# A change to a kernel

A Trainium2 kernel in raw Bass. Each change is traced through the code before it is run; then its result is given, and at the end why.

## The inputs

From the reference program:

~~~python
D_MODEL = 1024
BATCH = 1
SEQ = 512
DEPTH = 2
GRID_W = 64
NA_HEADS = 4
NA_HEAD_DIM = 64
NA_KH = 8
NA_KW = 16
NA_QB = 16
MLA_HEADS = 4
MLA_Q_LORA = 256
MLA_KV_LORA = 128
MLA_NOPE = 64
MLA_ROPE = 32
MLA_V = 64
GQA_HEADS = 8
GQA_KV_HEADS = 2
GQA_HEAD_DIM = 64
N_BRANCHES = 3
FFN_HIDDEN = -(-8 * D_MODEL // (3 * 256)) * 256
Q_BLOCK = 128
ROPE_THETA = 10000.0
AXIAL_THETA = 10000.0
NORM_EPS = 1e-6
N_MOD = 6
DEPTH_2 = 1
CHUNK = 64
EPS = 1e-6
D_A = D_MODEL
CONV_A = 3
D_B = D_MODEL
LRU_HEADS = 16
LRU_BW = D_B // LRU_HEADS
CONV_B = 4
LRU_C = 8.0
D_C = D_MODEL
RWKV_HEAD = 64
RWKV_HEADS = D_C // RWKV_HEAD
R_W = 64
R_A = 64
R_V = 32
R_G = 128
LNX_EPS = RWKV_HEAD * 1e-5
D_FF = 4 * D_MODEL
N_BRANCH = 3
COLS_A = 3 * D_A
COLS_B = 2 * D_B
COLS_GATE = N_BRANCH * D_MODEL
COLS_C = 3 * D_C + R_W + R_A + R_G
N_IN = COLS_A + COLS_B + COLS_GATE + COLS_C
_drawn_inputs = setup_inputs
def setup_inputs(seed=0):
    out = dict(first_inputs(seed))
    for name, value in second_inputs(seed + 1).items():
        if name != "x":
            out[name + "_2"] = value
    return out
def setup_inputs(seed=0):
    import zlib
    import numpy as np
    out = dict(_drawn_inputs(seed))
    spreads = {}
    factors = {'norm_mix_g': 5.019,
     'na_rpb': 4.078,
     'mla_q_norm_g': 8.0,
     'mla_kv_norm_g': 7.279,
     'gqa_q_norm_g': 8.0,
     'gqa_k_norm_g': 8.0,
     'merge_b_2': 8.0,
     'lru_conv_b_2': 8.0,
     'lru_ba_2': 172.362,
     'lru_bi_2': 64.0,
     'rwkv_w2_2': 8.0,
     'rwkv_a0_2': 5.005,
     'rwkv_a2_2': 4.858,
     'rwkv_lnx_g_2': 4.56,
     'rwkv_lnx_b_2': 33.58}
    for name, (base, spread) in spreads.items():
        noise = np.random.default_rng([zlib.crc32(name.encode()), seed]).standard_normal(out[name].shape)
        drawn = base * np.exp(spread * noise) if base else spread * noise
        out[name] = __import__('jax').numpy.asarray(drawn.astype(out[name].dtype))
    for name, factor in factors.items():
        out[name] = (out[name] * factor).astype(out[name].dtype)
    return out
~~~

## The kernel

This version passes the check below. Parts that the changes do not touch are left out, as marked.

~~~python
from contextlib import ExitStack, contextmanager
import numpy as np
import concourse.bass as bass
from concourse import mybir
ALU = mybir.AluOpType
ACT = mybir.ActivationFunctionType
AX_X = mybir.AxisListType.X
F32 = mybir.dt.float32
F32R = mybir.dt.float32r
P = 128
S = 512
D = 1024
KD = D // P
DEPTH = 2
GRID = 64
SKEW = 127 + GRID - 1
FFN = 2816
KF = FFN // P
NMOD = 6
EPS = 1e-6
RING = 4
AHEAD = 2
T_IN, T_MLA, T_MERGE, T_OUT, T_GU, T_DOWN = 0, 16, 20, 20 + 4 * KD, 20 + 5 * KD, 20 + 5 * KD + 2 * KF
T_LAYER = T_DOWN + 3 * KD
T_B2 = DEPTH * T_LAYER
T_M, T_SMALL = 12, 4
T_OUT2 = T_B2 + 2 + T_M * KD
T_MLP = T_OUT2 + KD
T_USED = T_MLP + 64
T_TOTAL = -(-T_USED // RING) * RING
FILL_IN = (14, 8, 10, 15, 6, 7, 9, 11, 12, 13)
IN_ORDER = (4, 5, 0, 1, 2, 3) + FILL_IN
NA, GQA, MLA, STEPS_ATT = 0, 8, 24, 32
FIRST = 6
def att_products():
    prods, slots = [], []
    def slot(tile, col=0, cols=1024):
        slots.append((tile, col, cols))
    def add(kind, n, steps, last=True):
        prods.append((kind, n, steps, len(slots) - 1, last))
    def gate(kind, g, m):
        slot(T_MERGE + 4 * m + g)
# ... lines 43 to 50 left out
    for m in range(KD):
        if m < len(small):
            kind, tile, col, cols, steps = small[m]
# ... lines 54 to 69 left out
PRODS, SLOTS = att_products()
PIDX = {(kind, n): p for p, (kind, n, _, _, _) in enumerate(PRODS)}
# ... lines 72 to 74 left out
def fills(s):
    return (4, 3, 3) if s < GQA else (3, 2, 1) if s < MLA - 1 else (2, 1, 1) if s < MLA else (5, 3, 4)
def ends():
    out, at = [], []
# ... lines 79 to 82 left out
    done = 0
# ... lines 84 to 92 left out
COMPACT = {10: (0, 2), 6: (8, 1), 7: (8, 1), 11: (12, 2), 12: (20, 2), 13: (28, 2)}
ROOT_OF = {14: 1, 8: 2, 10: 3, 6: 3, 7: 3, 11: 4, 12: 4, 13: 4}
ROOT_LAST = {14, 8, 7, 13}
R_LAYER = 6
TURNS = ((0, 0, 4), (1, 1, 5), (2, 2, 15), (3, 0, 8), (4, 1, 16))
TURN_AT = {4: (2,), 20: (3, 4)}
PARTS = sum(not last for *_, last in PRODS)
G_OUT = len(SLOTS)
G_GU, G_DOWN = G_OUT + KD, G_OUT + KD + 2 * KF
G_LAYER = G_DOWN + 3 * KD
G_B2 = DEPTH * G_LAYER
G_OUT2 = G_B2 + 2 + T_M * KD
G_MLP = G_OUT2 + KD
G_USED = G_MLP + 64
P_OUT = len(PRODS)
P_GU = P_OUT + KD
P_DOWN = P_GU + 2 * KF
P_LAYER = P_DOWN + KD
P_B2 = DEPTH * P_LAYER
# ... lines 112 to 117 stand in the diff
    l, n = divmod(g, G_LAYER)
    if n >= G_OUT:
        return T_LAYER * l + T_OUT + n - G_OUT, 0, 1024
    tile, col, cols = SLOTS[n]
    return T_LAYER * l + tile, col, cols
C_BANK, C_UNIT = 6, 2
CH = 4
RATE = 0.6065306597126334
LNX_EPS = 64e-5
LEVELS = 6
(W_MUK, W_MUV, W_MUR, W_W0, W_A0, W_KK, W_KA, W_RK, W_LG, W_LB, W_CB, W_CW, W_BA, W_BI, W_AP, W_CA, W_MB
# ... lines 129 to 131 left out
W_X = 34
# ... lines 133 to 136 left out
RW_BANK = {"LT": 2, "L": 4, "GB": 6, "MT": 2, "GK": 4, "X": 2, "T": 4, "TT": 6}
ACC, SC, PT, OB, SUM = 0, 2, 4, 6, 7
SH_M, SC_M, G_M, SH_F, SC_F, G_F = (KD * i for i in range(NMOD))
V_MIX, V_FFN, V_CQ, V_CKV, V_GQ, V_GK, V_LAYER = 0, 8, 16, 18, 19, 20, 21
HALF_SWAP = list(range(16, 32)) + list(range(16))
class Count:
    def __init__(self, const=0, terms=()):
        self.const, self.terms = const, tuple(terms)
    def __add__(self, n):
        return Count(self.const + n, self.terms)
    def __sub__(self, n):
        return self + -n
    def at(self, var, coef):
        return Count(self.const, self.terms + ((var, coef),))
    def half(self):
        assert all(c % 2 == 0 for _, c in self.terms)
        return Count(self.const // 2, ((v, c // 2) for v, c in self.terms))
    def mod(self, n):
        assert all(c % n == 0 for _, c in self.terms)
        return self.const % n
    def value(self):
        out = self.const
        for v, c in self.terms:
            out = v * c + out
        return out
class Steps:
    def __init__(self, eng, sem, per_loop, passed):
        self.passed = passed
        self.eng, self.sem, self.at, self.per_loop = eng, sem, Count(0), per_loop
    def __call__(self, ins):
        ins.then_inc(self.sem, 1)
        self.at = self.at + 1
    def sync(self):
        self.eng.wait_ge(self.sem, self.at.value())
    @contextmanager
    def loop(self, name, n, start=0):
        per = self.per_loop.get(name, 0)
        self.eng.sem_inc(self.passed, 1)
        with self.eng.Fori(start, n) as i:
            before = self.at
            self.at = Count(before.const - start * per, before.terms).at(i, per)
            base = self.at.const
            yield i
# ... lines 180 to 186 stand in the diff
    return mm(out, w_lo, r_hi, start=False, stop=last)
def build(nc, x, c, weights, ada_b, vec1, rpb, vec2_in, vecx_in, tables1, out):
    dram_bias = nc.dram_tensor("bias_rows", (DEPTH * 4 * 15, 127), F32, kind="Internal")
    dram_toeplitz = nc.dram_tensor("bias_toeplitz", (DEPTH * 4, GRID, 15, SKEW), F32, kind="Internal")
    with ExitStack() as ctx:
        def sb(name, shape, dt=F32, into=None):
            return (into or ctx).enter_context(nc.sbuf_tensor(name, shape, dt))
        def sem(name):
            return ctx.enter_context(nc.semaphore(name))
        ps = ctx.enter_context(nc.psum_tensor("ps", [P, 8, S], F32))
        xT = sb("xT", [P, KD, S])
        hR = sb("hR", [P, 2, KD, S], F32R)
        raw = sb("raw", [P, RING, 1024])
        wR = sb("wR", [P, RING, 2, 1024], F32R)
        ident = sb("ident", [P, P])
        ones = sb("ones", [P, P])
        blk = sb("blk", [P, P])
        epsb = sb("epsb", [P, 4])
        sq = sb("sq", [P, 2, S])
        work = sb("work", [P, 4, S])
        vecx = sb("vecx", [P, W_X])
        lm = sb("lm", [P, NMOD * KD])
        gs = sb("gs", [P, 2, KD])
        rt, rs, tmp, hf = (work[:, i, :] for i in range(4))
        region = ExitStack()
        with region:
            mod = sb("mod", [P, DEPTH * NMOD * KD], into=region)
            adab = sb("adab", [P, DEPTH * NMOD * KD], into=region)
            vl = sb("vl", [P, DEPTH * V_LAYER], into=region)
            lvec = sb("lv", [P, V_LAYER], into=region)
# ... lines 217 to 222 stand in the diff
                    pj = sb("pj", [P, 17, S], into=r2)
                    vt = sb("vt", [P, 3, 4, P], into=r2)
# ... lines 225 to 231 stand in the diff
                    rinv = sb("rinv", [P, 4], into=r2)
                    rq = sb("rq", [P, 36], into=r2)
                    with ExitStack() as r3:
                        bias = sb("bias", [P, 4, 14, GRID], into=r3)
                    with ExitStack() as r3:
                        mgacc = sb("mgacc", [P, KD, S], into=r3)
                with ExitStack() as r2:
                    mg = sb("mg", [P, 2, KD, S], F32R, into=r2)
            with ExitStack() as r:
                act_f = sb("act_f", [P, 2, KF, S], F32R, into=r)
# ... lines 242 to 250 stand in the diff
            with ExitStack() as r2:
                vec2 = sb("vec2", [P, KD, W_M], into=r2)
                half2 = sb("half2", [P, KD, W_M], into=r2)
                lev = sb("lev", [P, LEVELS + 4, P], into=r2)
                k1 = sb("k1", [P, KD], into=r2)
                sp = sb("sp", [P, 8, KD], into=r2)
                xaR = sb("xaR", [P, 2, S], F32R, into=r2)
                xgR = sb("xgR", [P, 2, S], F32R, into=r2)
                uR = sb("uR", [P, 2, S], F32R, into=r2)
                shf = sb("shf", [P, 2, S + 4], into=r2)
                kB, vB, rB, aB, gB, kkB, bnB, yB = (sb(n, [P, S], into=r2) for n in
                                                          ("kB", "vB", "rB", "aB", "gB", "kkB", "bnB", "yB"))
                dB, e1, e2 = (sb(n, [P, CH, P + 1], into=r2) for n in ("dB", "e1", "e2"))
                msum = dB[:].rearrange("p a n -> p (a n)")[:, 0:S]
                mid = sb("mid", [P, CH], into=r2)
                sg2 = sb("sg2", [P, 3, S], into=r2)
                mats = {n: sb("rw_" + n, [P, 2, CH, P], into=r2) for n in ("LT", "T", "TT", "X", "MT", "GB", "GK")}
# ... lines 268 to 281 left out
        s_in = sem("s_in")
        s_rows = sem("s_rows")
        s_pad = sem("s_pad")
        s_bias = sem("s_bias")
        raw_ready = [sem(f"raw_ready{i}") for i in range(RING)]
        hi_ready = [sem(f"hi_ready{i}") for i in range(RING)]
        tile_ready = sem("tile_ready")
        tile_used = sem("tile_used")
        ada_used = sem("ada_used")
        cs_tanh = sem("cs_tanh")
        s_c = sem("s_c")
        bank_free = [sem("bank_free0"), sem("bank_free1")]
# ... lines 294 to 301 left out
        scores_ready, max_ready, probs_ready = sem("scores_ready"), sem("max_ready"), sem("probs_ready")
        pv_done, o_used = sem("pv_done"), sem("o_used")
        ot_ready, ot_used = sem("ot_ready"), sem("ot_used")
        mg_ready = sem("mg_ready")
        up_tanh = sem("up_tanh")
        act_ready = sem("act_ready")
        vec_done, act_done = sem("vec_done"), sem("act_done")
        fin_ready = sem("fin_ready")
        acc_ready = sem("acc_ready")
        s_out = sem("s_out")
# ... lines 312 to 359 stand in the diff
            A = nc.scalar.activation
            done = Steps(act, act_done, {}, passed)
            act.wait_ge(s_pad, 1)
            act.dma_start(rows[:, 48:79], rpb).then_inc(s_rows, 16)
# ... lines 364 to 376 stand in the diff
            def root(q, r, width, eps=0):
                act.wait_ge(sq_used, (q + (1 + C_UNIT)).value())
                act.wait_ge(root_used, (r + 1).value())
                A(rt, ps[:, SUM, :], ACT.Sqrt, bias=epsb[:, eps:eps + 1], scale=1.0 / width).then_inc(root_ready, 1)
            def norm(q, r, p):
                for k in range(KD):
                    evacuated(act, p + k)
                    square(xT[:, k, :], q + k)
                root(q + (KD - 1), r, D)
            act.wait_ge(s_pad, 2)
            act.wait_ge(vec_done, 3)
# ... lines 388 to 397 stand in the diff
                        act.wait_ge(tile_used, TI + slot + 1)
                    else:
                        act.wait_ge(part_ready, PARTS * l + sum(not x[4] for x in PRODS[:p + 1]))
                def turn(j):
                    _, tile, _ = TURNS[j]
                    act.wait_ge(vt_turned, 5 * l + j + 1)
                    if 64 * l + 16 * (j // 3) > 0:
                        act.wait_ge(pv_done, 64 * l + 16 * (j // 3))
                    A(vt[:, tile].rearrange("p a n -> p (a n)"), ps[:, PT + j % 2, :], ACT.Copy).then_inc(vt_copied, 1)
                def evacuate(p):
                    kind, n = PRODS[p][:2]
                    bank = ACC + (PR + p) % 2
                    src, freed = ps[:, bank, :], bank_free[(PR + p) % 2]
# ... lines 411 to 413 left out
                    if kind == "in":
                        if n in NORMS:
                            square(src, Count(Q + KD + NORMS[n]))
                        gain = {10: V_GQ, 11: V_GQ, 12: V_GQ, 13: V_GQ, 6: V_CQ, 7: V_CQ + 1}.get(n)
                        scale = 0.125 if n in (0, 1) else 1.0 if gain is None else lvec[:, gain:gain + 1]
                        A(pj[:, n, :], src, ACT.Copy, scale=scale).then_inc(freed, 1)
                    elif kind == "q":
                        A(pj[0:96, n, :], ps[0:96, bank, :], ACT.Copy).then_inc(freed, 1)
                    elif kind == "k":
                        A(pj[0:64, 4 + n, :], ps[0:64, bank, :], ACT.Copy).then_inc(freed, 1)
                    elif kind == "v":
                        A(pj[:, (8, 16)[n], :], src, ACT.Copy).then_inc(freed, 1)
                    else:
# ... lines 427 to 430 left out
                        A(sg[:, j % 2, :], src, ACT.Tanh, scale=0.5).then_inc(freed, 1)
                def roots(t):
# ... lines 433 to 436 left out
                    act.wait_ge(sq_used, q + 1 + C_UNIT)
                    act.wait_ge(root_used, r + 1)
                    if t == 7:
                        A(rt[:, 0:8], ps[:, SUM, 0:8], ACT.Sqrt, bias=epsb[:, 0:1], scale=1.0 / 64)
                        A(rt[:, 8:12], ps[:, SUM, 8:12], ACT.Sqrt, bias=epsb[:, 0:1], scale=1.0 / 256).then_inc(root_ready, 1)
                    else:
                        A(rt[:, 12:36], ps[:, SUM, 12:36], ACT.Sqrt, bias=epsb[:, 0:1], scale=1.0 / 64).then_inc(root_ready, 1)
# ... lines 444 to 447 left out
                for s in range(STEPS_ATT + 1):
                    U = 64 * l + 2 * s
                    if s > 0:
                        for h in range(2):
# ... lines 452 to 454 left out
                            A(pT[:, h].rearrange("p a n -> p (a n)"), ps[:, PT + h, :], ACT.Copy).then_inc(p_copied, 1)
                    if s == STEPS_ATT:
                        break
                    for h in range(2):
# ... lines 459 to 463 left out
                        scale = (1.0 if s < GQA else
                                 rq[:, (0, 12, 20, 28)[(s - GQA) // 4] + 2 * b + h:][:, 0:1] if s < MLA else rq[:, 8 + b:9 + b])
                        n = 2 * (s % 2) + h
                        A(prob[:, h, :], ps[:, SC + h, :], ACT.Exp, bias=nmax[:, h:h + 1], scale=scale,
                          accum_out=rsum[:, n:n + 1]).then_inc(probs_ready, 1)
# ... lines 469 to 479 left out
                with done.loop("gu", KF // 2) as i:
                    for j in range(2):
                        act.wait_ge(act_ready, Count(j - 2 + C_UNIT + 1 + KF * l).at(i, 2).value())
                        act.wait_ge(tile_used, Count(TI + G_GU + 2 * j + 1).at(i, 4).value())
                        A(tg[:, j, :], ps[:, ACC, :], ACT.Tanh, scale=0.5).then_inc(up_tanh, 1)
# ... lines 485 to 490 left out
            for dst, src in ((vec2, vec2_in), (lev, tables1["levels"])):
                act.dma_start(dst[:], src).then_inc(s_in2, 16)
            act.wait_ge(sp_abs, 1)
            A(sp[:, 1, :], sp[:, 0, :], ACT.Exp, scale=-1.0).then_inc(sp_exp, 1)
            act.wait_ge(sp_w, 1)
            A(sp[:, 3, :], sp[:, 2, :], ACT.Ln).then_inc(sp_ln, 1)
            def bank_to(dst, p, t=None, func=ACT.Copy, **kw):
                if t is not None:
                    act.wait_ge(tile_used, (t + 1).value())
                A(dst, ps[:, ACC + p.mod(2), :], func, **kw).then_inc(bank_free[p.mod(2)], 1)
# ... lines 501 to 503 left out
            A(kB[0:64, :], kB[0:64, :], ACT.Tanh).then_inc(xw_tanh, 1)
            act.wait_ge(xw_ready, 2)
            A(vB[:], vB[:], ACT.Tanh, scale=0.5).then_inc(xw_tanh, 1)
            act.wait_ge(xin_ready, 2)
            act.wait_ge(vec2_ready, 1)
            with done.loop("m", KD) as m:
                Pm, Tm = Count(P_B2 + 2).at(m, P_M), Count(G_B2 + 2).at(m, T_M)
                PARTS0 = PARTS * DEPTH
                def part(n):
# ... lines 513 to 530 left out
                A(e1[:], dB[:], ACT.Exp, scale=-1.0).then_inc(e_ready, 1)
                A(e2[:], dB[:], ACT.Exp).then_inc(e_ready, 1)
# ... lines 533 to 536 left out
                A(sg2[:, 2, :], sg2[:, 0, :], ACT.Exp).then_inc(lru_ex, 1)
                A(yB[:], sg2[:, 0, :], ACT.Tanh, scale=-1.0).then_inc(lru_ex, 1)
                bank_to(msum, Pm + 9, Tm + 5)
                act.wait_ge(lq_ready, Count(1).at(m, 1).value())
                A(yB[:], yB[:], ACT.Sqrt).then_inc(lmul_ready, 1)
# ... lines 542 to 546 left out
                for j, dst in enumerate((vtok, btok, ktok)):
                    act.wait_ge(tok_psum, Count(j + 1).at(m, 3).value())
                    A(dst.rearrange("p a n -> p (a n)"), ps[:, 6 + j % 2, :], ACT.Copy).then_inc(tok_ready, 1)
                for c_ in range(CH):
                    for h in range(2):
                        act.wait_ge(u_psum, Count(2 * c_ + h + 1).at(m, 8).value())
                        A(us[:, h, :], ps[:, 2 + h, 0:64], ACT.Copy).then_inc(u_sb, 1)
                    for h in range(2):
                        act.wait_ge(sa_psum, Count(2 * c_ + h + 1).at(m, 8).value())
                        A(sas[:, h, :], ps[:, 4 + h, 0:64], ACT.Copy).then_inc(sa_sb, 1)
                act.wait_ge(y_psum, Count(1).at(m, 1).value())
                A(yB[:], ps[:, 6, :], ACT.Copy).then_inc(y_sb, 1)
# ... lines 559 to 573 left out
        def _(pe):
# ... lines 575 to 584 left out
            def product(t, p, r_hi, r_lo, h_from=None):
                slot, bank = need_tile(t), claim(p)
# ... lines 587 to 608 left out
            def steps_of(t, p, ks, r_hi, r_lo, signal, col=0, width=P, h_from=None):
                slot, bank = need_tile(Count(t)), claim(Count(p))
# ... lines 611 to 623 left out
            for l in range(DEPTH):
                Q, R, PR, TI = 24 * l, R_LAYER * l, P_LAYER * l, G_LAYER * l
# ... lines 626 to 630 left out
                def dense(first, end):
                    for p in range(first, end):
                        kind, n, _, slot, last = PRODS[p]
# ... lines 634 to 638 left out
                        elif kind == "q":
                            pe.wait_ge(lat_ready, 3 * l + 3)
                            slot_, bank = need_tile(Count(t)), claim(Count(PR + p))
                            for k in range(2):
                                col = k * 192 + (n % 2) * 96
# ... lines 644 to 648 left out
                        elif kind == "k":
                            slot_, bank = need_tile(Count(t)), claim(Count(PR + p))
                            col = 64 * (n % 2)
# ... lines 652 to 663 left out
                def turn(j):
                    _, _, tile = TURNS[j]
                    evacuated(pe, Count(PR + {4: 0, 5: 1, 15: PIDX["in", 15], 8: PIDX["v", 0], 16: PIDX["v", 1]}[tile]))
                    before = 64 * l + {0: 0, 1: 0, 2: 8, 3: 40, 4: 40}[j]
# ... lines 668 to 672 left out
                def sum_tile(t):
# ... lines 674 to 676 left out
                    src = sq[:, q.mod(2), :]
# ... lines 678 to 680 left out
                    col, n = COMPACT[t]
                    if t == 6:
                        return
                    for b in range(4):
                        out, cols = ps[:, SUM, col + n * b:col + n * b + n], slice(b * P, (b + 1) * P)
# ... lines 686 to 737 left out
                def fill(n):
# ... lines 739 to 768 left out
                for u in range(KD):
                    slot, bank = need_tile(Count(TI + G_OUT + u)), claim(Count(PR + P_OUT + u))
# ... lines 771 to 775 left out
                    mm.then_inc(tile_used, 1)
                sum_of_sums(Count(Q + 16), Count(R + 5), Count(2 * l + 1))
                pe.sem_inc(passed, 1)
# ... lines 779 to 781 left out
                pe.wait_ge(act_ready, KF + C_UNIT + KF * l)
                for u in range(KD):
                    bank = claim(Count(PR + P_DOWN + u))
                    for t in range(3):
                        slot = need_tile(Count(TI + G_DOWN + 3 * u + t))
                        for k in range(8 * t, min(8 * t + 8, KF)):
                            col = (k - 8 * t) * P
                            mm = three_passes(MM, ps[:, bank, :], weight(slot, 0, col), weight(slot, 1, col),
                                              act_f[:, 0, k, :], act_f[:, 1, k, :], k == 0, k == KF - 1)
                        mm.then_inc(tile_used, 1)
# ... lines 792 to 797 left out
            pe.sem_inc(passed, 1)
            with pe.Fori(0, KD) as m:
# ... lines 800 to 802 left out
                slot = need_tile(Tm + T_SMALL)
                for j, (lo_, hi_, col, src) in enumerate(((0, 64, 0, xaR), (64, P, 0, xaR), (0, P, 1, xgR), (0, P, 2, uR), (0, P, 3, uR))):
# ... lines 805 to 809 left out
                    mm.then_inc(part_ready if j < 4 else tile_used, 1)
# ... lines 811 to 817 left out
                for kind, h, lv in RW:
# ... lines 819 to 829 left out
                    for cc in range(CH):
                        cols = slice(cc * P, (cc + 1) * P)
# ... lines 832 to 848 left out
                for cc in range(CH):
                    n = 2 * cc
                    old, cols = state[:, cc % 2, :], slice(cc * P, (cc + 1) * P)
# ... lines 852 to 873 left out
                MM(ps[:, 3, :], blk[:], bnB[:], start=True, stop=True).then_inc(bn_sum, 1)
                product(Tm + 10, Pm + 14, h_hi, h_lo)
                pe.wait_ge(y_sb, Count(1).at(m, 1).value())
                MM(ps[:, 2, :], blk[:], yB[:], start=True, stop=True).then_inc(mean_ready, 1)
# ... lines 878 to 884 left out
            for hh in range(2):
                pe.sem_inc(passed, 1)
                with pe.Fori(0, 4) as i:
# ... lines 888 to 890 left out
                pe.wait_ge(mlp_ready, 16 + C_UNIT + 16 * hh)
                for u in range(KD):
                        bank = claim(Count(P_MLP + 24 * hh + 16 + u))
                        for t in range(2):
                            slot = need_tile(Count(G_MLP + 32 * hh + 16 + 2 * u + t))
                            for k in range(8):
                                mm = three_passes(MM, ps[:, bank, :], weight(slot, 0, k * P), weight(slot, 1, k * P),
                                                  mlpR[:, 0, 8 * t + k, :], mlpR[:, 1, 8 * t + k, :], t + k == 0, t * 8 + k == 15)
                            mm.then_inc(tile_used, 1)
            sum_of_sums(Count(Q1 + KD), Count(R1 + 1), Count(2 * DEPTH + 2))
        @block.vector
        def _(dve):
            V = nc.vector
            v = Steps(dve, vec_done, STEPS, passed)
            for b in range(2):
# ... lines 906 to 912 stand in the diff
            v(V.memset(ones[:], 1.0))
            for j, e in enumerate((EPS, 0.0, LNX_EPS)):
                ins = V.memset(epsb[:, j:j + 1], e)
                if j < 2:
                    v(ins)
# ... lines 918 to 941 stand in the diff
                dve.wait_ge(root_used, (r + 2).value())
            def split(hi, lo, full, signal, n=1):
                v(V.tensor_copy(hi, full))
                v.sync()
                V.tensor_tensor(lo, full, hi, ALU.subtract).then_inc(signal, n)
            def norm(r, H, scale, shift):
                take_root(r)
                for k in range(KD):
                    full, add = (tmp, hf)[k % 2], lm[:, shift + k:shift + k + 1]
                    if k >= 2:
                        dve.wait_ge(h_ready, (H + (k - 1)).value())
                    v(V.scalar_tensor_tensor(full, xT[:, k, :], gs[:, scale, k:k + 1], rs, ALU.mult, ALU.mult))
# ... lines 954 to 956 left out
                    V.scalar_tensor_tensor(hR[:, 1, k, :], full, add, hR[:, 0, k, :], ALU.add, ALU.subtract).then_inc(h_ready, 1)
            def residual(t, p, m, gate):
                dve.wait_ge(tile_used, (t + 1).value())
                xm = xT[:, m, :]
                V.scalar_tensor_tensor(xm, ps[:, ACC + p.mod(2), :], lm[:, m + gate:m + gate + 1], xm, ALU.mult, ALU.add
                                       ).then_inc(bank_free[p.mod(2)], 1)
            def add_square(q, k):
                dve.wait_ge(sq_ready, (q + (k + 1)).value())
                if k == 1:
                    V.tensor_tensor(tmp, sq[:, q.mod(2), :], sq[:, (q + 1).mod(2), :], ALU.add).then_inc(sq_used, 2)
                elif k > 1:
                    ins = V.tensor_tensor(tmp, sq[:, (q + k).mod(2), :], tmp, ALU.add)
                    ins.then_inc(sq_used, 1)
                if k:
                    dve.wait_ge(sq_used, (q + (k + 1 + C_UNIT)).value())
                if k == KD - 2:
                    dve.sem_inc(acc_ready, 1)
# ... lines 974 to 985 stand in the diff
                v(V.tensor_tensor(bv, bv, colmask[:].unsqueeze(1).broadcast_to([P, 56, GRID]), ALU.add))
                v.sync()
                def ended(p):
                    dve.wait_ge(tile_used, TI + PRODS[p][3] + 1)
                def post(p):
                    kind, m = PRODS[p][:2]
                    gate = GATES.index((GATE_OF[kind], m))
                    evacuated(dve, Count(PR + PIDX[GATE_OF[kind], m]))
                    ended(p)
                    b = (PR + p) % 2
                    if kind == "na":
                        V.scalar_tensor_tensor(mgacc[:, m, :], sg[:, gate % 2, :], 1.0, ps[:, ACC + b, :], ALU.add, ALU.mult
                                               ).then_inc(bank_free[b], 1)
                        return
                    V.scalar_tensor_tensor(tmp, sg[:, gate % 2, :], 1.0, ps[:, ACC + b, :], ALU.add, ALU.mult
                                           ).then_inc(bank_free[b], 1)
                    evacuated(dve, Count(PR + p))
                    if kind == "gqa":
                        v(V.tensor_tensor(mgacc[:, m, :], mgacc[:, m, :], tmp, ALU.add))
# ... lines 1005 to 1010 left out
                    V.scalar_tensor_tensor(mg[:, 1, m, :], tmp, 0.5, mg[:, 0, m, :], ALU.mult, ALU.subtract).then_inc(mg_ready, 1)
                    dve.wait_ge(mg_ready, KD * l + m + 2)
                def rope(t):
                    evacuated(dve, Count(PR + PIDX["in", t]))
                    dve.sem_inc(passed, 1)
# ... lines 1016 to 1020 left out
                    V.tensor_tensor(pj[:, t, :], pj[:, t, :], hf, ALU.add).then_inc(rope_ready, 1)
# ... lines 1022 to 1035 left out
                def q_root(r, at, end, factors):
                    dve.wait_ge(root_ready, R + r + 1)
                    V.reciprocal(rq[:, at:end], rt[:, at:end]).then_inc(root_used, 1)
# ... lines 1039 to 1042 left out
                def kr_rope():
                    evacuated(dve, Count(PR + PIDX["in", 9]))
                    dve.sem_inc(passed, 1)
# ... lines 1046 to 1055 left out
                def q_rope(h):
                    evacuated(dve, Count(PR + PIDX["q", h]))
                    q1 = pj[64:96, h, :]
                    dve.sem_inc(passed, 1)
# ... lines 1060 to 1097 left out
                def maxima(s):
                    b = s % 4
                    for h in range(2):
                        u, src = 64 * l + 2 * s + h, ps[:, SC + h, :]
                        dve.wait_ge(scores_ready, u + 1)
                        if s < GQA:
                            bb = bias[:, 2 * (s // 4) + h, 6 - 2 * b:14 - 2 * b, :].rearrange("p j n -> p (j n)")
                            dve.sem_inc(passed, 1)
# ... lines 1106 to 1108 left out
                        else:
                            scale = (rq[:, (0, 12, 20, 28)[(s - GQA) // 4] + 2 * b + h:][:, 0:1] if s < MLA else rq[:, 8 + b:9 + b])
                            v(V.tensor_reduce(top[:, h:h + 1], src, AX_X, ALU.max, negate=True))
                            v.sync()
                            V.tensor_scalar(nmax[:, h:h + 1], top[:, h:h + 1], scale, None, ALU.mult).then_inc(max_ready, 1)
                def outputs(s):
# ... lines 1115 to 1121 left out
                    tile = s // 4 if s < GQA else 4 + (s - GQA) // 4 if s < MLA else 2 + (s - MLA) // 4
                    if s == GQA + 12:
                        ended(PIDX["v", 1])
                    dve.wait_ge(ot_ready, 32 * l + s + 1)
                    hi, lo = (oT[:, part, tile, (s % 4) * P:(s % 4 + 1) * P] for part in (0, 1))
                    v(V.tensor_copy(hi, ps[:, OB, P:2 * P]))
                    v.sync()
                    V.tensor_tensor(lo, ps[:, OB, P:2 * P], hi, ALU.subtract).then_inc(ot_used, 1)
                for s in range(STEPS_ATT):
                    maxima(s)
                    for p, early in ENDS[s]:
                        if early and PRODS[p][0] in GATE_OF:
                            post(p)
                    between(s)
# ... lines 1136 to 1141 stand in the diff
                outputs(STEPS_ATT - 1)
# ... lines 1143 to 1148 stand in the diff
                        add_square(Count(Q + 16), u - 1)
                for k in range(KD):
# ... lines 1151 to 1168 stand in the diff
                        add_square(Count(Q + 24), u - 1)
                for k in range(KD):
                    evacuated(dve, Count(PR + P_DOWN + k))
            Q0, R0, H0 = 24 * DEPTH + KD, R_LAYER * DEPTH + 1, 2 * KD * DEPTH
            TT, TS, STT = V.tensor_tensor, V.tensor_scalar, V.scalar_tensor_tensor
            dve.sem_inc(m_done, 1)
            dve.sem_inc(shifted, 2)
            dve.sem_inc(mlp_ready, C_UNIT)
            v(V.tensor_copy(gs[:, 0, :], vecx[:, X_N1:X_N1 + KD]))
            v(V.tensor_copy(gs[:, 1, :], vecx[:, X_N2:X_N2 + KD]))
            v(V.memset(lm[:, 0:KD], 0.0))
            v.sync()
            take_root(Count(R0 - 1))
            for k in range(KD):
                STT(xT[:, k, :], xT[:, k, :], vecx[:, X_F1 + k:X_F1 + k + 1], rs, ALU.mult, ALU.mult).then_inc(xf_ready, 1)
# ... lines 1184 to 1193 left out
            V.tensor_scalar(sp[:, 2, :], sp[:, 1, :], 1.0, None, ALU.add).then_inc(sp_w, 1)
# ... lines 1195 to 1212 left out
            def shift(dst, j, mu, signal, count):
                v(TT(tmp, shf[:, j, 2:S + 2], shf[:, j, 3:S + 3], ALU.subtract))
                v.sync()
                STT(dst, tmp, mu, shf[:, j, 3:S + 3], ALU.mult, ALU.add).then_inc(signal, 1)
# ... lines 1217 to 1229 left out
            dve.sem_inc(vec2_ready, 1)
            with v.loop("m", KD) as m:
# ... lines 1232 to 1234 left out
                def col(table, *at):
# ... lines 1236 to 1266 left out
                TT(dB[:], dB[:], mid[:].unsqueeze(2).broadcast_to([P, CH, P + 1]), ALU.subtract).then_inc(d_ready, 1)
                evacuated(dve, Pm + 7)
                evacuated(dve, Pm + 8)
                TS(sg2[:, 0, :], sg2[:, 0, :], 1.0, col(sp, 6), ALU.add, ALU.mult).then_inc(la_ready, 1)
# ... lines 1271 to 1277 left out
                STT(yB[:], yB[:], 2.0, tmp, ALU.mult, ALU.mult).then_inc(lq_ready, 1)
# ... lines 1279 to 1283 left out
                V.tensor_tensor_scan(tmp, sg2[:, 2, :], hf, 0.0, ALU.mult, ALU.add).then_inc(lru_done, 1)
# ... lines 1285 to 1309 left out
                dve.wait_ge(tile_used, (Tm + 9).value())
                STT(shf[:, 0, 3:S + 3], msum, 1.0, ps[:, ACC, :], ALU.mult, ALU.mult).then_inc(bank_free[0], 1)
# ... lines 1312 to 1316 left out
                STT(tmp, shf[:, 0, 3:S + 3], vec(vec2, W_CA + 2), tmp, ALU.mult, ALU.add).then_inc(shifted, 1)
                once(shifted, 5 + 2, 5)
                dve.wait_ge(tile_used, (Tm + 10).value())
                TT(tmp, tmp, ps[:, ACC + 1, :], ALU.mult).then_inc(bank_free[1], 1)
# ... lines 1321 to 1326 left out
                for n, (kind, h, lv) in enumerate(RW):
# ... lines 1328 to 1330 left out
                    src = ps[:, RW_BANK[kind] + h, :].rearrange("p (a n) -> p a n", a=CH)
                    if kind in ("LT", "MT", "GB", "GK"):
                        mask = lev[:, LEVELS + (2 if kind in ("LT", "MT") else 3), :]
                        TT(mats[kind][:, h], src, mask.unsqueeze(1).broadcast_to([P, CH, P]), ALU.mult).then_inc(mat_used, 1)
# ... lines 1335 to 1349 left out
                for cc in range(CH - 1):
                    for h in range(2):
# ... lines 1352 to 1354 left out
                        src = ps[rows_, 7, 0:64]
                        if cc:
                            v(TT(new, src, old, ALU.add))
                            v.sync()
                            src = new
# ... lines 1360 to 1385 left out
                hi, lo = (mR[:, part, bass.ds(m, 1), :].rearrange("p a n -> p (a n)") for part in (0, 1))
# ... lines 1387 to 1404 left out
            for hh in range(2):
                with v.loop("mlp1", 4) as i:
                    for u in range(4):
# ... lines 1408 to 1411 left out
                        hi, lo = (mlpR[:, part, bass.ds(i * 4 + u, 1), :].rearrange("p a n -> p (a n)") for part in (0, 1))
# ... lines 1413 to 1432 left out
def first_weights(a, np):
    out = []
    for l in range(DEPTH):
# ... lines 1436 to 1449 left out
        gu = a["ffn_w_gate_up"][l]
# ... lines 1451 to 1454 left out
def second_weights(a, np):
    w = a["w_in_2"][0]
    rwkv = 8 * D
    col = lambda start: tiles_of(w[:, start:start + D], np)
# ... lines 1459 to 1484 left out
def constants(np):
# ... lines 1486 to 1488 left out
    axial = np.stack([np.concatenate([rc, cc] * 2, 0), np.concatenate([rsn, csn] * 2, 0)], 1)
    mc, ms = rope_table(t, 16, np)
    rope = np.zeros((P, 2, S), np.float32)
# ... lines 1492 to 1501 left out
def kernel(**inputs):
# ... lines 1503 to 1508 left out
    vec1 = np.concatenate([columns(v) for l in range(DEPTH) for v in (
# ... lines 1510 to 1517 left out
    vecx = np.concatenate([columns(v) for v in (a["norm1_g_2"][0], a["norm2_g_2"][0], a["final_g_2"], mu[3 * D:], a["final_norm_g"])], 1)
# ... lines 1519 to 1534 left out
~~~

## The check

Each version is built for the chip and then run in the instruction-level simulator with its race detector on. The run must end, and the outputs must be finite and agree with the reference within bounds. A version can fail by a data race, a semaphore race, a deadlock, NaN or inf, wrong values, a read of memory that it has not written, or a refusal by the build. The simulator fills memory that was never written with NaN and refuses most reads of bytes that still belong to an earlier tile.

## Change 1, to the kernel above

~~~diff
--- before.py
+++ after.py
@@ -112,6 +112,31 @@
 P_M = 16
 P_OUT2 = P_B2 + 2 + P_M * KD
 P_MLP = P_OUT2 + KD
+N_ADA = DEPTH * NMOD * KD
+N_FIRST = 2 * KD
+def modulation():
+    due, after, starts, done = {}, [], {}, 0
+    fill = [sum(fills(s)) for s in range(STEPS_ATT)]
+    for p in range(FIRST, len(PRODS)):
+        for s in range(STEPS_ATT):
+            if sum(fill[:s]) >= done and s not in starts:
+                starts[s] = PRODS[p][3]
+        done += PRODS[p][2]
+    places = [(("step", s), 3 if s >= MLA else 1, starts[s]) for s in range(STEPS_ATT)]
+    places += [(("post", m), 1, PRODS[PIDX["mla", m]][3]) for m in range(KD)]
+    left = N_ADA - N_FIRST - sum(n for _, n, _ in places)
+    places += [(("gu", j), left * (j + 1) // KF - left * j // KF, G_GU + 2 * j) for j in range(KF)]
+    for place, n, slot in places:
+        due[place] = n
+        after += [slot + 3] * n
+    assert len(after) == N_ADA - N_FIRST
+    return due, after
+DUE, AFTER = modulation()
+RAW = [("mod", j) for j in range(N_FIRST)]
+for g_ in range(G_USED):
+    RAW.append(("tile", g_))
+    RAW += [("mod", N_FIRST + n) for n, after_ in enumerate(AFTER) if after_ == g_]
+RAW_AT = {what: r for r, what in enumerate(RAW)}
 def ring_source(g):
     if g >= G_B2:
         return T_B2 + g - G_B2, 0, 1024
@@ -180,7 +205,7 @@
             made = self.at.const - base
             assert made == per, (name, made)
         self.at = before + (n - start) * per
-STEPS = {"mod": 1, "gu": 2, "m": 53, "mlp1": 4, "mlp2": 0, "mlp": 16}
+STEPS = {"m": 53, "mlp1": 4, "mlp2": 0, "mlp": 16}
 def three_passes(mm, out, w_hi, w_lo, r_hi, r_lo, first, last):
     mm(out, w_hi, r_hi, start=first, stop=False)
     mm(out, w_hi, r_lo, start=False, stop=False)
@@ -217,6 +242,7 @@
             tab = sb("tab", [P, 2, S], into=region)
             tabm = sb("tabm", [P, 2, S], into=region)
             colmask = sb("colmask", [P, GRID], into=region)
+            cs = sb("cs", [P, D], into=region)
             with ExitStack() as r:
                 oT = sb("oT", [P, 2, 8, S], F32R, into=r)
                 with ExitStack() as r2:
@@ -225,7 +251,7 @@
                     pT = sb("pT", [P, 2, 4, P], into=r2)
                     prob = sb("prob", [P, 2, S], into=r2)
                     osb = sb("osb", [P, 2, P], into=r2)
-                    sg = sb("sg", [P, 2, S], into=r2)
+                    sg = sq
                     nmax = sb("nmax", [P, 2], into=r2)
                     top = sb("top", [P, 2], into=r2)
                     rsum = sb("rsum", [P, 4], into=r2)
@@ -242,9 +268,7 @@
                 tg = sb("tg", [P, 2, S], into=r)
             with ExitStack() as r:
                 rows = sb("rows", [DEPTH * 60, 127], into=r)
-                cs = sb("cs", [P, 2, D], into=r)
-                dots = sb("dots", [P, RING], into=r)
-                prod = sb("prod", [P, D], into=r)
+                ctanh = sb("ctanh", [P, D], into=r)
         passed = sem("passed")
         with ExitStack() as r:
             mR = sb("mR", [P, 2, KD, S], F32R, into=r)
@@ -312,48 +336,44 @@
         def evacuated(eng, p):
             eng.wait_ge(bank_free[p.mod(2)], ((p - p.mod(2)).half() + C_BANK + 1).value())
         block = ctx.enter_context(nc.Block())
-        N_ADA = DEPTH * NMOD * KD
         @block.sync
         def _(sp):
-            sp.dma_start(cs[:, 0, :], c.broadcast_to([P, D])).then_inc(s_c, 16)
-            for u in range(RING):
-                sp.dma_start(raw[:, u, :], weights[u]).then_inc(raw_ready[u], 16)
-            for dst, src in ((adab, ada_b), (vl, vec1), (tab, tables1["axial"]), (vecx, vecx_in), (tabm, tables1["rope"]),
-                             (colmask, tables1["colmask"]), (ident, tables1["ident"]), (blk, tables1["blk"]),
-                             (xT, x)):
-                sp.dma_start(dst[:], src).then_inc(s_in, 16)
-            with sp.Fori(1, N_ADA // RING) as i:
-                for u in range(RING):
-                    sp.wait_ge(ada_used, i * RING + (u - RING + 2))
-                    sp.dma_start(raw[:, u, :], weights[bass.ds(i * RING + u, 1)].rearrange("a p n -> (a p) n")
-                                 ).then_inc(raw_ready[u], 16)
-            for u in range(RING):
-                sp.wait_ge(ada_used, N_ADA - RING + 2 + u)
-                sp.dma_start(raw[:, u, :], weights[N_ADA + ring_source(u)[0]]).then_inc(raw_ready[u], 16)
-            for g in range(RING, G_USED):
-                tile, col, cols = ring_source(g)
-                sp.wait_ge(tile_ready, g - RING + 1)
-                sp.dma_start(raw[:, g % RING, 0:cols], weights[N_ADA + tile, :, col:col + cols]).then_inc(raw_ready[g % RING], 16)
+            sp.dma_start(cs[:], c.broadcast_to([P, D])).then_inc(s_c, 16)
+            for r, (what, n) in enumerate(RAW):
+                if r == RING:
+                    for dst, src in ((xT, x), (adab, ada_b), (vl, vec1), (tab, tables1["axial"]), (vecx, vecx_in),
+                                     (tabm, tables1["rope"]), (colmask, tables1["colmask"]), (ident, tables1["ident"]),
+                                     (blk, tables1["blk"])):
+                        sp.dma_start(dst[:], src).then_inc(s_in, 16)
+                if r >= RING:
+                    before, number = RAW[r - RING]
+                    if before == "mod":
+                        sp.wait_ge(ada_used, number + 1)
+                    else:
+                        sp.wait_ge(tile_ready, number + 1)
+                tile, col, cols = (n, 0, 1024) if what == "mod" else ring_source(n)
+                source = weights[tile if what == "mod" else N_ADA + tile, :, col:col + cols]
+                sp.dma_start(raw[:, r % RING, 0:cols], source).then_inc(raw_ready[r % RING], 16)
             sp.wait_ge(fin_ready, KD)
             sp.dma_start(out, xT[:]).then_inc(s_out, 16)
             sp.wait_ge(s_out, 16)
         @block.gpsimd
         def _(pool):
             def cast(g):
-                u, cols = g % RING, ring_source(g)[2]
-                pool.wait_ge(raw_ready[u], (g // RING + N_ADA // RING + 1) * 16)
+                u, cols, r = g % RING, ring_source(g)[2], RAW_AT["tile", g]
+                pool.wait_ge(raw_ready[r % RING], (r // RING + 1) * 16)
                 if g >= RING:
                     pool.wait_ge(tile_used, g - RING + 1)
                 pool.sem_inc(passed, 1)
-                pool.dma_start(wR[:, u, 0, 0:cols], raw[:, u, 0:cols]).then_inc(hi_ready[u], 16)
+                pool.dma_start(wR[:, u, 0, 0:cols], raw[:, r % RING, 0:cols]).then_inc(hi_ready[u], 16)
             for g in range(AHEAD):
                 cast(g)
             for g in range(G_USED):
                 if g + AHEAD < G_USED:
                     cast(g + AHEAD)
-                u, cols = g % RING, ring_source(g)[2]
+                u, cols, r = g % RING, ring_source(g)[2], RAW_AT["tile", g]
                 pool.wait_ge(hi_ready[u], (g // RING + 1) * 16)
-                nc.gpsimd.tensor_tensor(wR[:, u, 1, 0:cols], raw[:, u, 0:cols], wR[:, u, 0, 0:cols], ALU.subtract
+                nc.gpsimd.tensor_tensor(wR[:, u, 1, 0:cols], raw[:, r % RING, 0:cols], wR[:, u, 0, 0:cols], ALU.subtract
                                         ).then_inc(tile_ready, 1)
         @block.scalar
         def _(act):
@@ -364,13 +384,14 @@
             act.wait_ge(s_rows, 16)
             act.dma_start(dram_bias.ap(), rows[:]).then_inc(s_rows, 16)
             act.wait_ge(s_c, 16)
-            A(cs[:, 1, :], cs[:, 0, :], ACT.Tanh, scale=0.5).then_inc(cs_tanh, 1)
+            A(ctanh[:], cs[:], ACT.Tanh, scale=0.5).then_inc(cs_tanh, 1)
+            act.wait_ge(s_rows, 32)
+            def toeplitz(l):
+                for lh in range(4 * l, 4 * l + 4):
+                    act.dma_start(bass.AP(dram_toeplitz, GRID * 15 * SKEW * lh, [[SKEW, 15], [15 * SKEW + 1, GRID], [1, 127]]),
+                                  bass.AP(dram_bias, 127 * 15 * lh, [[127, 15], [0, GRID], [1, 127]])).then_inc(s_rows, 16)
+            toeplitz(0)
             act.wait_ge(s_in, 16 * 9)
-            act.wait_ge(s_rows, 32)
-            for lh in range(DEPTH * 4):
-                act.dma_start(bass.AP(dram_toeplitz, GRID * 15 * SKEW * lh, [[SKEW, 15], [15 * SKEW + 1, GRID], [1, 127]]),
-                              bass.AP(dram_bias, 127 * 15 * lh, [[127, 15], [0, GRID], [1, 127]])).then_inc(s_rows, 16)
-            act.wait_ge(s_rows, 32 + 16 * DEPTH * 4)
             def square(src, q):
                 act.wait_ge(sq_used, (q + (1 - 2 + C_UNIT)).value())
                 A(sq[:, q.mod(2), :], src, ACT.Square).then_inc(sq_ready, 1)
@@ -388,10 +409,13 @@
             for l in range(DEPTH):
                 Q, R, PR, TI = 24 * l, R_LAYER * l, P_LAYER * l, G_LAYER * l
                 norm(Count(Q), Count(R), Count(PR - KD))
+                act.wait_ge(s_rows, 32 + 64 * (l + 1))
                 for half in range(2):
                     for h in range(4):
                         src = dram_toeplitz.ap()[l * 4 + h, :, 1 - half:15 - half, GRID - 1:127]
                         act.dma_start(bias[64 * half:64 * half + 64, h], src).then_inc(s_bias, 16)
+                if l == 0:
+                    toeplitz(1)
                 def ended(p):
                     slot, last = PRODS[p][3:]
                     if last:
@@ -906,7 +930,6 @@
                 dve.sem_inc(bank_free[b], C_BANK)
             dve.sem_inc(sq_used, C_UNIT)
             dve.sem_inc(root_used, 1)
-            dve.sem_inc(ada_used, 1)
             dve.sem_inc(mg_ready, 1)
             dve.sem_inc(act_ready, C_UNIT)
             V.memset(rows[:], 0.0).then_inc(s_pad, 1)
@@ -918,24 +941,28 @@
                 else:
                     ins.then_inc(s_pad, 1)
             dve.wait_ge(cs_tanh, 1)
-            v(V.tensor_scalar(cs[:, 1, :], cs[:, 1, :], 1.0, 0.5, ALU.add, ALU.mult))
+            v(V.tensor_scalar(ctanh[:], ctanh[:], 1.0, 0.5, ALU.add, ALU.mult))
             v.sync()
-            v(V.tensor_tensor(cs[:, 0, :], cs[:, 0, :], cs[:, 1, :], ALU.mult))
+            v(V.tensor_tensor(cs[:], cs[:], ctanh[:], ALU.mult))
             v.sync()
-            with v.loop("mod", N_ADA // RING) as i:
-                for u in range(RING):
-                    dve.wait_ge(raw_ready[u], i * 16 + 16)
-                    dve.wait_ge(ada_used, i * RING + (u + 1))
+            def modulate(first, n):
+                for j in range(first, first + n):
+                    r = RAW_AT["mod", j]
+                    dve.wait_ge(raw_ready[r % RING], (r // RING + 1) * 16)
                     dve.sem_inc(passed, 1)
-                    V.tensor_tensor_reduce(prod[:], raw[:, u, :], cs[:, 0, :], 1.0, 0.0, ALU.mult, ALU.add,
-                                           accum_out=dots[:, u:u + 1]).then_inc(ada_used, 1)
-                dve.wait_ge(ada_used, i * RING + (RING + 1))
-                dve.sem_inc(passed, 1)
-                v(V.tensor_copy(mod[:, bass.ds(i * RING, RING)], dots[:]))
-                v.sync()
+                    V.tensor_tensor_reduce(raw[:, r % RING, :], raw[:, r % RING, :], cs[:], 1.0, 0.0, ALU.mult, ALU.add,
+                                           accum_out=mod[:, j:j + 1]).then_inc(ada_used, 1)
+                return first + n
+            rows_done = modulate(0, N_FIRST)
             dve.wait_ge(s_in, 16 * 9)
-            v(V.tensor_tensor(mod[:], mod[:], adab[:], ALU.add))
-            v.sync()
+            def take_modulation(l, first, end):
+                a = l * NMOD * KD
+                dve.wait_ge(ada_used, a + end)
+                v(V.tensor_tensor(lm[:, first:end], mod[:, a + first:a + end], adab[:, a + first:a + end], ALU.add))
+                v.sync()
+            def take_gain(n, scale, gain):
+                v(V.scalar_tensor_tensor(gs[:, n, :], lm[:, scale:scale + KD], 1.0, lvec[:, gain:gain + KD], ALU.add, ALU.mult))
+                v.sync()
             def take_root(r):
                 dve.wait_ge(root_ready, (r + 1).value())
                 V.reciprocal(rs, rt).then_inc(root_used, 1)
@@ -974,12 +1001,10 @@
             for l in range(DEPTH):
                 Q, R, PR, TI = 24 * l, R_LAYER * l, P_LAYER * l, G_LAYER * l
                 H = 2 * KD * l
-                v(V.tensor_copy(lm[:], mod[:, l * NMOD * KD:(l + 1) * NMOD * KD]))
                 v(V.tensor_copy(lvec[:], vl[:, l * V_LAYER:(l + 1) * V_LAYER]))
                 v.sync()
-                v(V.scalar_tensor_tensor(gs[:, 0, :], lm[:, SC_M:SC_M + KD], 1.0, lvec[:, V_MIX:V_MIX + KD], ALU.add, ALU.mult))
-                v(V.scalar_tensor_tensor(gs[:, 1, :], lm[:, SC_F:SC_F + KD], 1.0, lvec[:, V_FFN:V_FFN + KD], ALU.add, ALU.mult))
-                v.sync()
+                take_modulation(l, 0, N_FIRST)
+                take_gain(0, SC_M, V_MIX)
                 norm(Count(R), Count(H), 0, SH_M)
                 dve.wait_ge(s_bias, 128 * l + 128)
                 bv = bias[:].rearrange("p h j n -> p (h j) n")
@@ -1136,6 +1161,8 @@
                     if s:
                         outputs(s - 1)
                     behind(s)
+                    if l == 0:
+                        rows_done = modulate(rows_done, DUE["step", s])
                     for p, early in ENDS[s]:
                         if not early and PRODS[p][0] in GATE_OF:
                             post(p)
@@ -1143,6 +1170,10 @@
                 for p in range(MERGED, P_OUT):
                     if PRODS[p][0] in GATE_OF:
                         post(p)
+                        if l == 0:
+                            rows_done = modulate(rows_done, DUE["post", PRODS[p][1]])
+                take_modulation(l, N_FIRST, NMOD * KD)
+                take_gain(1, SC_F, V_FFN)
                 for u in range(KD):
                     residual(Count(TI + G_OUT + u), Count(PR + P_OUT + u), u, G_M)
                     if u:
@@ -1151,18 +1182,18 @@
                     evacuated(dve, Count(PR + P_OUT + k))
                 norm(Count(R + 5), Count(H + KD), 1, SH_F)
                 dve.wait_ge(h_ready, H + 2 * KD)
-                with v.loop("gu", KF // 2) as i:
-                    for j in range(2):
-                        t, p = Count(TI + G_GU + 2 * j).at(i, 4), Count(PR + P_GU + 2 * j).at(i, 4)
-                        dve.wait_ge(up_tanh, Count(j + 1 + KF * l).at(i, 2).value())
-                        V.scalar_tensor_tensor(tmp, tg[:, j, :], 1.0, ps[:, ACC, :], ALU.add, ALU.mult).then_inc(bank_free[0], 1)
-                        evacuated(dve, p)
-                        dve.wait_ge(tile_used, (t + 2).value())
-                        V.scalar_tensor_tensor(hf, ps[:, ACC + 1, :], 0.5, tmp, ALU.mult, ALU.mult).then_inc(bank_free[1], 1)
-                        evacuated(dve, p + 1)
-                        hi, lo = (act_f[:, part, bass.ds(i * 2 + j, 1), :].rearrange("p a n -> p (a n)") for part in (0, 1))
-                        split(hi, lo, hf, act_ready)
-                        dve.wait_ge(act_ready, Count(j + 1 + C_UNIT + KF * l).at(i, 2).value())
+                for j in range(KF):
+                    t, p = Count(TI + G_GU + 2 * j), Count(PR + P_GU + 2 * j)
+                    dve.wait_ge(up_tanh, j + 1 + KF * l)
+                    V.scalar_tensor_tensor(tmp, tg[:, j % 2, :], 1.0, ps[:, ACC, :], ALU.add, ALU.mult).then_inc(bank_free[0], 1)
+                    evacuated(dve, p)
+                    dve.wait_ge(tile_used, (t + 2).value())
+                    V.scalar_tensor_tensor(hf, ps[:, ACC + 1, :], 0.5, tmp, ALU.mult, ALU.mult).then_inc(bank_free[1], 1)
+                    evacuated(dve, p + 1)
+                    split(act_f[:, 0, j, :], act_f[:, 1, j, :], hf, act_ready)
+                    dve.wait_ge(act_ready, j + 1 + C_UNIT + KF * l)
+                    if l == 0:
+                        rows_done = modulate(rows_done, DUE["gu", j])
                 for u in range(KD):
                     residual(Count(TI + G_DOWN + 3 * u + 2), Count(PR + P_DOWN + u), u, G_F)
                     if u:
~~~

### Trace

1. The diff in order.
 - New `modulation()`: builds `DUE` and `AFTER`; from them come `RAW` and `RAW_AT`, the load order of the four `raw` slots.
 - `STEPS` loses "mod" and "gu".
 - Buffers: `cs` becomes [P, D] in `region`; `sg = sq`; `dots`, `prod` go; `ctanh` comes.
 - Sync queue: one loop over `RAW`, waiting on `ada_used` or `tile_ready`.
 - Pool: `raw` slot is now `r % RING`, the `wR` slot stays `g % RING`.
 - ACT: tanh into `ctanh`; `toeplitz(0)` early, `toeplitz(1)` inside layer 0; `s_rows` thresholds.
 - DVE: the `ada_used` seed of 1 goes; `modulate`, `take_modulation`, `take_gain`; the gate/up loop is unrolled; modulations are called in steps, posts and gate/up.

2. Ring counters. The seed `dve.sem_inc(ada_used, 1)` is removed, and the new waits are `sp.wait_ge(ada_used, number + 1)`, so row j finished means j+1. For r = 4, the earlier entry is mod 0, wait 1. For r = 16 (tile 0), the earlier entry is mod 12, wait 13. Readers wait `(r // RING + 1) * 16`: r = 0 gives 16, r = 4 gives 32, r = 16 gives 80. One load per slot is in flight, because the next load waits for the consumer of r-4. For tiles, `tile_ready` comes from the subtract, which itself waits for the hi cast, so both readers of `raw` are finished. The counts close.

3. The in-place `V.tensor_tensor_reduce(raw[...], raw[...], cs[:], ...)` writes its own source elementwise, and `accum_out` is a distinct column of `mod`. Is `cs` ready? It is written by the multiply with `ctanh`, then `v.sync()`. Consecutive rows use different slots; the same slot again needs a new DMA ordered by `ada_used`. `take_modulation` waits `ada_used >= a + end` before reading `mod`. For l = 0 that is 16, then 48; for l = 1, 64, then 96. `adab` is covered by `s_in` 144. Closed.

4. `s_rows`. rpb gives 16, the `dram_bias` store 32, and four toeplitz DMAs 96. The wait for l = 0 is 32 + 64 = 96, and `toeplitz(1)` is issued only after that wait, so 96 needs all of the first four. For l = 1 the wait is 160, the full total. Closed.

5. Now the load order itself, by hand. `fill = [sum(fills(s)) ...]`: 10 for s < 8, 6 for s = 8..22, 4 for s = 23, 12 from s = 24 on. The loop runs `for p in range(FIRST, len(PRODS))` with `done = 0` at p = 6. The test is `if sum(fill[:s]) >= done and s not in starts:`. At p = 6: s = 0 gives 0 >= 0, s = 1 gives 10 >= 0, s = 24 gives 80+90+4 = 174 >= 0, s = 31 gives 258 >= 0. Every s passes on the first product, so `starts[s] = PRODS[6][3]` for all 32 steps. Later products find every s already in `starts` and change nothing.

6. What does that do to `AFTER`? `places` gives one row to each of steps 0..23 and three to each of steps 24..31: 24 + 24 = 48 rows, all with the same `slot + 3`. `IN_ORDER` puts six in-products before `FILL_IN`, with 16 in-tiles at T_IN; with one slot per in-product, `PRODS[6][3]` is 6 and `after` is 9. The lines that fill `SLOTS` are partly left out, but equality of all 48 values does not depend on them. Neither the assert on length nor the dictionary objects.

7. `RAW` then reads: mods 0..15 at r = 0..15, tiles 0..9 at r = 16..25, mods 16..63 at r = 26..73, tile 10 at r = 74. The sync loop at r = 74 looks at `RAW[70]`, mod 16 + 44 = 60, and waits `ada_used >= 61`. So 45 of the 48 rows must be consumed before tile 10 is even loaded.

8. Who consumes them? Only `rows_done = modulate(rows_done, DUE["step", s])`, placed after `maxima(s)`, `outputs(s - 1)` and `behind(s)` in DVE order. Steps 0..23 consume 24; 21 more need steps 24..30. So DVE must pass step 30 of layer 0 before tile 10 arrives. Could DVE get there without PE? `maxima(s)` has `dve.wait_ge(scores_ready, u + 1)`, and for step 30 that is u = 60 or 61, so PE scores for step 30 must be done.

9. Can PE get to step 30 with tiles 0..9? The filled products are due inside the steps: step 0 to 2 hold 30 fill units, and four in-products of 8 units end at 32, so the product on tile 10 starts in step 3. Its `need_tile` blocks the in-order PE stream. Even setting the fill timing aside, steps from 24 are MLA: their scores need "q" and "k" products, which wait for `lat_ready` and read tiles from T_MLA, after the in-tiles of `FILL_IN` such as 6 and 7 (tiles 10 and 11). `FILL_IN` has ten members and only four are loaded. There is no path.

10. The cycle is then: the sync queue waits for `ada_used` 61; DVE would raise it but waits for `scores_ready`; PE would raise that but waits for tile 10; Pool's cast of tile 10 waits for its `raw_ready`; and that needs the sync queue. The queue is one stream and cannot pass the blocked wait. No other engine increments `ada_used`.

11. Does something fail earlier? `sg = sq`: the tanh of a gate writes bytes that PE reads as squares. By `FILL_IN`, 10 x 8 = 80 units fill steps 0..7, so gates come after them; the waits in front of the tanh are left out. In any case the DVE stops around step 3 or 4 with no gate reached. Later squares wait on `evacuated(act, p + k)`, after the posts on DVE. Space: `cs` adds 4 KiB to `region` and `sg` gives 4 KiB back, so the attention branch does not grow; the act_f branch is 92 KiB plus `region`, and its limit is not in sight.

12. The unrolled gate/up body keeps its thresholds: j = 0 waits `up_tanh` 1, j = 21 waits 22, matching the ACT loop's i, j numbering; `j % 2` matches `tg`. Closed, and not reached.

13. Weighing: the collapse of `starts` to one slot is certain on every schedule and blocks layer 0 early in attention. The alias of `sg` is at most possible and later. The forecast is a hang with the sync queue at `ada_used >= 61` and PE waiting for tile 10.

Verdict before the run: it deadlocks (chance of passing: 4 in 100).

### Result

The version deadlocked.

~~~text
DeadlockException: Deadlock detected!
simulate(): machine quiescent with 7 timeline(s) still parked — deadlock:
  Core 0: PL waits for SP, SP waits for PL.
  The program has branches, so an instruction said to be still to come may never run.
  Core 0: PL is stuck at I-1229 (EventSemaphore, just before kernel.py:368): raw_ready2 (Sem147) is 112 and must be >= 304. SP I-119 (DMACopy, kernel.py:356) would add 16, but comes 2 instructions after I-115, where SP is stuck; 131 more instructions would add to it.
  Core 0: SP is stuck at I-115 (DMACopy, kernel.py:356): tile_ready (Sem153) is 8 and must be >= 9. PL I-1232 (TensorTensor, kernel.py:376) would add 1, but comes 2 instructions after I-1229, where PL is stuck; 451 more instructions would add to it.
  Core 0: PE is stuck at I-6043 (EventSemaphore, just before kernel.py:210): tile_ready (Sem153) is 8 and must be >= 9. PL I-1232 (TensorTensor, kernel.py:376) would add 1, but comes 2 instructions after I-1229, where PL is stuck; 451 more instructions would add to it.
  Core 0: DVE is stuck at I-14764 (TensorCopy, kernel.py:1152): ot_ready (Sem178) is 0 and must be >= 1. PE I-6048 (Matmult, kernel.py:760) would add 1, but comes 4 instructions after I-6043, where PE is stuck; 63 more instructions would add to it.
  Core 0: ACT is stuck at I-4029 (EventSemaphore, just before kernel.py:479): p_turned (Sem169) is 2 and must be >= 3. PE I-6068 (Matmult, kernel.py:746) would add 1, but comes 20 instructions after I-6043, where PE is stuck; 125 more instructions would add to it.
~~~

## Trying a fix

Steps 5 to 7 found the collapsed `starts`, but the message shows an earlier cycle. PL's `raw_ready2` 304 is load 19 of slot 2, r = 74, tile 10; 112 ends at r = 26. SP at r = 28 waits for `RAW[24]`, tile 8: `tile_ready` 9. Pool issues `cast(10)` before subtracting tile 8, so each waits for the other; PE also lacks tile 8. `>=` in `modulation()` set this off. Each step needs the product in progress: its first product ending beyond `sum(fill[:s])`. Spreading alone is insufficient: three rows after one tile put tile g+2 five loads beyond g, and load g+4 needs g subtracted. Pool must cast ahead only within `RING` loads. Bounding it there also covers the post and gate/up rows, keeping every row's place.

~~~diff
--- before.py
+++ after.py
@@ -120,5 +120,5 @@
     for p in range(FIRST, len(PRODS)):
         for s in range(STEPS_ATT):
-            if sum(fill[:s]) >= done and s not in starts:
+            if sum(fill[:s]) < done + PRODS[p][2] and s not in starts:
                 starts[s] = PRODS[p][3]
         done += PRODS[p][2]
@@ -367,9 +367,9 @@
                 pool.sem_inc(passed, 1)
                 pool.dma_start(wR[:, u, 0, 0:cols], raw[:, r % RING, 0:cols]).then_inc(hi_ready[u], 16)
-            for g in range(AHEAD):
-                cast(g)
+            ahead = 0
             for g in range(G_USED):
-                if g + AHEAD < G_USED:
-                    cast(g + AHEAD)
+                while ahead < min(g + AHEAD + 1, G_USED) and RAW_AT["tile", ahead] - RAW_AT["tile", g] < RING:
+                    cast(ahead)
+                    ahead += 1
                 u, cols, r = g % RING, ring_source(g)[2], RAW_AT["tile", g]
                 pool.wait_ge(hi_ready[u], (g // RING + 1) * 16)
~~~

Before subtracting g, Pool now waits only for loads that need entries before g. Rows follow the product in progress, so its predecessor's tile is used and tiles through slot+3 stay available. Cast order and counts remain unchanged. The risks are a step using more than four slots in left-out lines, and the `sg = sq` alias, whose waits are partly hidden. Both look likely sound, so a pass is favoured. Chance of passing: 73 in 100.

The patched version passed the check.

The run passes, so the two hunks together break the wait cycle; neither was run alone, and the patched version was not run on a chip. The patch cures the fault and keeps the interleaved rows. It gives up some early casts: Pool casts a tile that lies `RING` or more entries after tile g only after the subtract of tile g. Another place is `modulation()`, by allowing at most one row between tile g and tile g + 2, but not with all 80 interleaved rows read in layer 0; that was not run. The forecast's slot margin rests on left-out lines.

## Why change 1 failed

The rule, from the code: a queue stopped at a wait runs nothing behind it, so a load needed before a subtract must not itself wait for that subtract. The earlier kernel loaded every row before tile 0, then one tile per entry, so a cast two tiles ahead needed only the tile two before the one being subtracted. Such a cycle would hang a chip too; the Trainium skill, "Debugging Trainium Hangs", names unsatisfiable semaphore waits as a cause.

The trace in hindsight. The hang was reached through a partly wrong cycle. Steps 5 to 7 decided it: the message bears out the collapsed `starts` and tile 10 at r = 74.

Step 10, "the sync queue waits for `ada_used` 61": SP stops earlier, at r = 28, on `tile_ready`; the pair is SP and Pool, through `AHEAD = 2`, which no step traced.
Step 11, "stops around step 3 or 4": DVE waits for `ot_ready` >= 1, the `outputs(0)` call at s = 1, and not for `scores_ready` as step 10 has it.
Step 13, "`ada_used` >= 61 and PE waiting for tile 10": PE waits for `tile_ready` 9, tile 8.

Step 9's eight units per product rested on left-out lines. The doubt over `sg = sq` is settled for the check: the patched version keeps it.

To carry over. When other loads are interleaved into a shared ring, check that a consumer which casts AHEAD tiles early can get that tile's load without first freeing the slot of the tile it has not yet finished: here tile g + AHEAD must lie fewer than RING entries after tile g, or its cast must be put off until after the subtract of tile g.
